# A change to a kernel

A Trainium2 kernel in raw Bass. Each change is traced through the code before it is run; then its result is given, and at the end why.

## The inputs

From the reference program:

~~~python
D_MODEL = 1024
BATCH = 1
SEQ = 256
DEPTH = 2
N_MIXERS = 3
N_ATTN_LAYERS = len(range(0, DEPTH, N_MIXERS))
N_CONV_LAYERS = len(range(1, DEPTH, N_MIXERS))
N_SGU_LAYERS = len(range(2, DEPTH, N_MIXERS))
ATTN_HEADS = 8
ATTN_HEAD_DIM = D_MODEL // (2 * ATTN_HEADS)
Q_BLOCK = 128
REL_BUCKETS = 32
REL_MAX_DIST = 128
CONV_WIDTH = 3
SGU_CHUNK = 128
SGU_GROUPS = 8
SGU_GROUP_DIM = D_MODEL // SGU_GROUPS
PEER_HEADS = 8
PEER_NKEYS = 128
PEER_EXPERTS = PEER_NKEYS * PEER_NKEYS
PEER_KEY_DIM = 256
PEER_HALF = PEER_KEY_DIM // 2
PEER_TOPK = 16
PEER_TOKEN_BLOCK = 128
EPS = 1e-6
kernel_name = "hybrid_diffattn_shortconv_gmlp_peer"
F32 = jnp.float32
_drawn_inputs = setup_inputs
def setup_inputs(seed: int = 0) -> dict:
    key = jax.random.key(seed)
    ks = iter(jax.random.split(key, 32))
    D = D_MODEL
    NA, NC, NS = N_ATTN_LAYERS, N_CONV_LAYERS, N_SGU_LAYERS
    DH = ATTN_HEAD_DIM
    def nrm(shape, scale):
        return jax.random.normal(next(ks), shape, F32) * scale
    return {
        "x": nrm((BATCH, SEQ, D), 1.0),
        "rel_bias": nrm((REL_BUCKETS, ATTN_HEADS), 0.5),
        "norm_mix": 1.0 + nrm((DEPTH, D), 0.02),
        "norm_ffn": 1.0 + nrm((DEPTH, D), 0.02),
        "attn_w_qkv": nrm((NA, D, 3 * D), D ** -0.5),
        "attn_q_gain": 1.0 + nrm((NA, DH), 0.02),
        "attn_k_gain": 1.0 + nrm((NA, DH), 0.02),
        "attn_lam_q1": nrm((NA, DH), 0.1),
        "attn_lam_k1": nrm((NA, DH), 0.1),
        "attn_lam_q2": nrm((NA, DH), 0.1),
        "attn_lam_k2": nrm((NA, DH), 0.1),
        "attn_sub_gain": 1.0 + nrm((NA, 2 * DH), 0.02),
        "attn_w_o": nrm((NA, D, D), D ** -0.5),
        "conv_w_in": nrm((NC, D, 3 * D), D ** -0.5),
        "conv_w": nrm((NC, CONV_WIDTH, D), CONV_WIDTH ** -0.5),
        "conv_w_out": nrm((NC, D, D), D ** -0.5),
        "sgu_w_in": nrm((NS, D, 2 * D), D ** -0.5),
        "sgu_v_gain": 1.0 + nrm((NS, D), 0.02),
        "sgu_w_s": nrm((NS, SGU_GROUPS, SGU_CHUNK, SGU_CHUNK), SGU_CHUNK ** -0.5),
        "sgu_b_s": 1.0 + nrm((NS, SGU_GROUPS, SGU_CHUNK), 0.02),
        "sgu_w_out": nrm((NS, D, D), D ** -0.5),
        "peer_w_q": nrm((DEPTH, D, PEER_HEADS * PEER_KEY_DIM), D ** -0.5),
        "peer_keys": nrm((DEPTH, PEER_HEADS, 2, PEER_NKEYS, PEER_HALF), PEER_HALF ** -0.5),
        "peer_u": nrm((DEPTH, PEER_EXPERTS, D), D ** -0.5),
        "peer_v": nrm((DEPTH, PEER_EXPERTS, D), 0.25),
    }
def setup_inputs(seed=0):
    import zlib
    import numpy as np
    out = dict(_drawn_inputs(seed))
    spreads = {}
    factors = {'attn_lam_q2': 2.799, 'attn_lam_k2': 5.201, 'attn_lam_k1': 2.87}
    for name, (base, spread) in spreads.items():
        noise = np.random.default_rng([zlib.crc32(name.encode()), seed]).standard_normal(out[name].shape)
        drawn = base * np.exp(spread * noise) if base else spread * noise
        out[name] = __import__('jax').numpy.asarray(drawn.astype(out[name].dtype))
    for name, factor in factors.items():
        out[name] = (out[name] * factor).astype(out[name].dtype)
    return out
~~~

## The kernel

This version passes the check below. Parts that the changes do not touch are left out, as marked.

~~~python
import math
from contextlib import ExitStack
import numpy as np
import concourse.bass as bass
from concourse import mybir
F32 = mybir.dt.float32
U32 = mybir.dt.uint32
ALU = mybir.AluOpType
ACT = mybir.ActivationFunctionType
AX = mybir.AxisListType
P = 128
D = 1024
SEQ = 256
DEPTH = 2
KT = D // P
HEADS = 8
DH = 64
BUCKETS = 32
MAX_DIST = 128
PH = 8
TOPK = 16
NKEYS = 128
EXPERTS = NKEYS * NKEYS
SLOTS = PH * TOPK
RING = 8
SPLIT = 2
WINDOWS = DEPTH * (SEQ // P)
ALL = WINDOWS * SLOTS
CHUNK = 512
EPS = 1e-6
LAM_INIT = 0.8 - 0.6 * math.exp(-0.3 * 0)
LOW = -3.0e38
MASKED = -1.0e30
# ... lines 34 to 41 left out
CONSTS = {}
# ... lines 43 to 45 left out
CONST_COLUMNS = sum(size for _, size in CONSTS.values())
def steady_of(n):
    start = (n - 1) * SLOTS
    return {name: start + at for name, at in AT[n].items()}
AT = (
# ... lines 51 to 63 left out
SECOND_HEAD = 0
FIRST_NORM = 8
LATE_RANK_PROJECT = {1: 0, 2: 25, 3: 50}
RANK_AT = {(1, 2): 133, (1, 3): 149}
HALF = KT // 2
RANK_PIECES = {(0, 1): 2, (0, 2): 2, (0, 3): 1, (1, 0): 2}
LATE_IN_PROJECT = {2: 9, 1: 17, 5: 33, 3: 41}
SHARED = {(1, "in", 0), (1, "in", 4), (1, "in", 5), (1, "out", 0), (1, "wq", 3),
          (3, "in", 2), (3, "in", 3), (3, "out", 0), (3, "out", 1), (3, "wq", 2), (3, "wq", 3)}
PARTS = 2
DEEP = KT // PARTS
WARM = 3
def pieces(n, c):
    return RANK_PIECES.get((n, c), 1)
def ranked_at(n, c):
    if (n, c) in RANK_AT:
        return RANK_AT[n, c]
    return 13 + (steady_of(n)[f"wq{c}"] if n else LATE_RANK_PROJECT[c])
def gates_from(n, c):
    return 15 // pieces(n, c) + 1
class Pool:
    def __init__(self, banks, written, read):
        self.banks, self.written, self.read = banks, written, read
        self.number = {}
    def begin(self, key):
        self.number[key] = len(self.number)
    def bank(self, key):
        return self.banks[self.number[key] % 2]
    def read_sem(self, key):
        return self.read[self.number[key] % 2]
    def written_sem(self, key):
        return self.written[self.number[key] % 2]
    def times(self, key):
        return self.number[key] // 2
def along(sides, slot):
    for side in sides:
        while side["due"] is not None and side["due"] <= slot:
            side["due"] = next(side["steps"], None)
def begun(*steps):
    return [{"steps": s, "due": 0} for s in steps]
def build(nc, consts, x_rows, x_cols, bias_rows, ffn_rows, w_qkv, w_o, conv_w_in, conv_w_out, peer_w_q, peer_keys, peer_uv, out):
    with ExitStack() as ctx:
        def sb(name, shape, dt=F32):
            return ctx.enter_context(nc.sbuf_tensor(name, shape, dt))
        def psum(name):
            return ctx.enter_context(nc.psum_tensor(name, [P, 512], F32))
        def sem(name):
            return ctx.enter_context(nc.semaphore(name))
        h = sb("h", [P, 2, D])
        xf = sb("xf", [P, 2, D])
        xT = sb("xT", [P, KT, P])
        xT1 = xf[:, 1, :].rearrange("p (k t) -> p k t", k=KT)
        const = sb("const", [P, CONST_COLUMNS])
        def of_const(name):
            at, size = CONSTS[name]
            return const[:, at:at + size]
# ... lines 120 to 176 left out
        def pool_of(name, banks=None):
            return Pool(banks or [psum(f"{name}0"), psum(f"{name}1")], [sem(f"{name}_written{i}") for i in range(2)],
                        [sem(f"{name}_read{i}") for i in range(2)])
        pp, tt, ss, ff = pool_of("pp"), pool_of("tt"), pool_of("ss"), pool_of("ff", acc)
        x_in = [sem("x_in0"), sem("x_in1")]
        x_cols_in = [sem("x_cols_in0"), sem("x_cols_in1")]
        x_first_in = sem("x_first_in")
        const_in = sem("const_in")
# ... lines 185 to 193 left out
        v_first_used = sem("v_first_used")
        x_scaled = sem("x_scaled")
        mix_scaled = sem("mix_scaled")
        ffn_scaled = sem("ffn_scaled")
# ... lines 198 to 229 left out
        STREAM = 0
# ... lines 231 to 245 left out
        def ring_at(s):
            return (2, 3, 6, 7, 4, 5, 0, 1)[s % RING]
        def slot(s):
            return ring[:, ring_at(s), :], uv_in[ring_at(s)], 16 * (s // RING + 1)
        def in_order(n):
            return sorted(range(6), key=lambda c: AT[n][f"in{c}"])
        def values_pool(n):
            return ss if n else ff
        def query_rows(n, c):
            if n == 0 and c < 3:
                return rows[:, 0:CHUNK] if c == 0 else rows[:, CHUNK:2 * CHUNK]
            return rows1[:, c % 2 * CHUNK:(c % 2 + 1) * CHUNK]
        def mixed_rows(n, c):
            if n == 0:
                return rows[:, c * CHUNK:(c + 1) * CHUNK] if c < 3 else rows1[:, 0:CHUNK]
            return rows1[:, c * CHUNK:(c + 1) * CHUNK]
        def held(n, what, c):
            return held_at[(n - 1 if (n, what, c) in SHARED else n, what, c)]
        def weights(n, what, c):
            place, before = held(n, what, c)
            return places[place].rearrange("p (k n) -> p k n", k=KT)
        def copied(eng, pool, *keys):
            for key in keys:
                eng.wait_ge(pool.read_sem(key), pool.times(key) + 1)
        def written(eng, pool, key):
            eng.wait_ge(pool.written_sem(key), pool.times(key) + 1)
        block = ctx.enter_context(nc.Block())
        @block.tensor
        def _(pe):
# ... lines 275 to 279 left out
            def wait_weights(n, what, c, k):
# ... lines 281 to 289 left out
                elif k == 0:
                    pe.wait_ge(w_in[place], 16 * (before + 1))
            def project_part(pool, n, what, c, src, ks, columns=slice(0, CHUNK), part=""):
                by_row = weights(n, what, c)
                width = columns.stop - columns.start
                key = (n, what + part, c)
                if ks[0] == 0:
                    take(pool, key)
                bank = pool.bank(key)
                for k in ks:
                    wait_weights(n, what, c, k)
                    mm = nc.tensor.matmul(bank[:, 0:width], src[:, k, :], by_row[:, k, columns], start=(k == 0), stop=(k == KT - 1))
                    if k == KT - 1:
                        mm.then_inc(pool.written_sem(key), 1)
                    elif k % DEEP == DEEP - 1 and held(n, what, c)[0] == STREAM:
                        mm.then_inc(part_used, 1)
            def project(pool, n, what, c, src, at, ks=range(KT)):
                for i, k in enumerate(ks):
                    yield at + i
                    project_part(pool, n, what, c, src, (k,))
            def transpose4(key, tiles):
                bank = take(tt, key)
# ... lines 312 to 314 left out
            def tiles(src, first, count=4):
                return [src[:, (first + j) * P:(first + j + 1) * P] for j in range(count)]
            def turn_qk(n, what, c):
                pe.wait_ge(q_normed if what == "q" else k_normed, 2 * n + c + 1)
                transpose4((n, what, c), tiles(mixed_rows(n, c if what == "q" else 2 + c), 0))
            def logits(n, pair):
                nk = (n + 1) * P
                for m in range(2):
                    key = (n, "logits", 2 * pair + m)
                    bank = take(ss, key)
                    for i in range(2):
                        mm = nc.tensor.matmul(bank[:, i * SEQ:i * SEQ + nk], qTa[m * DH:(m + 1) * DH, 2 * pair + i, :],
                                              kTh[m * DH:(m + 1) * DH, 2 * pair + i, 0:nk], start=True, stop=True)
                    mm.then_inc(ss.written_sem(key), 1)
            def turn_attention(n, c, kb):
                pe.wait_ge(attn_ready, 2 * n + c + 1)
                transpose4((n, "attn", 2 * c + kb), [attn[:, i, kb * P:(kb + 1) * P] for i in range(4)])
            def mix_values(n, c):
                copied(pe, tt, *((n, "attn", 2 * c + kb) for kb in range(n + 1)))
                for m in range(n + 1):
                    copied(pe, ff if m and c == 0 else pp, (m, "in", 4 + c))
                bank = take(values_pool(n), (n, "values", c))
                for i in range(4):
                    head = 4 * c + i
                    for kb in range(n + 1):
                        mm = nc.tensor.matmul(bank[:, i * P:(i + 1) * P], aT[:, kb, i, :],
                                              vrows[:, kb, head * P:(head + 1) * P], start=(kb == 0), stop=(kb == n))
                mm.then_inc(values_pool(n).written_sem((n, "values", c)), 1)
            def turn_y(n, c):
                pe.wait_ge(y_ready, 2 * n + c + 1)
                transpose4((n, "y", c), tiles(rows, 4 * c))
            def turn_h(n, what, c):
                if what == "f":
                    pe.wait_ge(h_ready, 2 * n + c + 1)
                else:
                    pe.wait_ge(h_finished, 2 * (n - 2) + c + 1)
                transpose4((n, what, c), tiles(h[:, n % 2, :], 4 * c))
            def turn_queries(n, c, part="", js=range(2)):
                copied(pe, pp, (n, "wq" + part, c))
                transpose4((n, "qt" + part, c), tiles(query_rows(n, c), 2 * js[0], 2 * len(js)))
            def score_keys(n, c, part="", js=range(2)):
                pe.wait_ge(keys_in, 16 * (n // 2 + 1))
                copied(pe, tt, (n, "qt" + part, c))
                key = (n, "score" + part, c)
                bank = take(ss, key)
                for j in range(2 * js[0], 2 * js[0] + 2 * len(js)):
                    mm = nc.tensor.matmul(bank[:, j * P:(j + 1) * P], qT[:, j, :], keysT[:, 4 * c + j, :], start=True, stop=True)
                mm.then_inc(ss.written_sem(key), 1)
            def front():
                low, high, every = range(4), range(4, KT), range(KT)
                pe.wait_ge(warm_ready, 1)
                for _ in range(WARM):
                    nc.tensor.matmul(acc[0][:, :], diag[:, 0, :], diag[:, 0:4, :].rearrange("p a t -> p (a t)"), start=True, stop=True)
                pe.wait_ge(const_in, 16)
                pe.wait_ge(x_scaled, 1)
                by_row = weights(0, "in", 0)
                bank = take(pp, (0, "in", 0))
                for k in every:
                    if k < 3:
                        pe.wait_ge(w_first_in[k], 16)
                    if k == 4:
                        pe.wait_ge(x_scaled, 2)
                        pe.wait_ge(w_first_in[3], 16)
                    if k == 6:
                        pe.wait_ge(w_in[4], 16)
                    mm = nc.tensor.matmul(bank[:, :], xT[:, k, :], by_row[:, k, :], start=(k == 0), stop=(k == KT - 1))
                mm.then_inc(pp.written_sem((0, "in", 0)), 1)
                project_part(pp, 0, "in", 2, xT, every)
                project_part(pp, 0, "in", 1, xT, every)
                turn_qk(0, "q", 0)
                turn_qk(0, "k", 0)
                project_part(pp, 0, "in", 3, xT, range(0, 3))
                copied(pe, tt, (0, "q", 0), (0, "k", 0))
                logits(0, 0)
                project_part(pp, 0, "in", 3, xT, range(3, 6))
                logits(0, 1)
                project_part(pp, 0, "in", 3, xT, range(6, KT))
                turn_qk(0, "q", 1)
                project_part(pp, 0, "in", 4, xT, every)
                turn_qk(0, "k", 1)
                project_part(pp, 0, "in", 5, xT, range(0, 2))
                copied(pe, tt, (0, "q", 1), (0, "k", 1))
                logits(0, 2)
                turn_attention(0, 0, 0)
                project_part(pp, 0, "in", 5, xT, range(2, 3))
                logits(0, 3)
                mix_values(0, 0)
                project_part(pp, 0, "in", 5, xT, range(3, KT))
                turn_y(0, 0)
                copied(pe, tt, (0, "y", 0))
                project_part(pp, 0, "out", 0, yT, range(0, 2))
                turn_attention(0, 1, 0)
                project_part(pp, 0, "out", 0, yT, range(2, 3))
                mix_values(0, 1)
                project_part(pp, 0, "out", 0, yT, range(3, 4))
                project_part(pp, 0, "out", 1, yT, low)
                turn_y(0, 1)
                copied(pe, tt, (0, "y", 1))
                project_part(pp, 0, "out", 0, yT, high)
                project_part(pp, 0, "out", 1, yT, range(4, 6))
                turn_h(0, "f", 0)
                project_part(pp, 0, "out", 1, yT, range(6, KT))
                copied(pe, tt, (0, "f", 0))
                project_part(pp, 0, "wq", 0, xT, low, slice(0, 256), "a")
                turn_h(0, "f", 1)
                copied(pe, tt, (0, "f", 1))
                project_part(pp, 0, "wq", 0, xT, high, slice(0, 256), "a")
                pe.wait_ge(x_scaled, 3)
                project_part(ff, 1, "in", 0, xT1, range(0, 1))
                turn_queries(0, 0, "a", range(0, 1))
                project_part(ff, 1, "in", 0, xT1, range(1, 2))
                score_keys(0, 0, "a", range(0, 1))
                project_part(pp, 0, "wq", 0, xT, every, slice(256, 512), "b")
                project_part(ff, 1, "in", 0, xT1, range(2, 4))
                turn_queries(0, 0, "b", range(1, 2))
                project_part(ff, 1, "in", 0, xT1, range(4, 6))
                score_keys(0, 0, "b", range(1, 2))
                project_part(ff, 1, "in", 0, xT1, range(6, KT))
                project_part(ff, 1, "in", 4, xT1, every)
            def rank(n, c, at):
                if n and c == 0:
                    for half in range(2):
                        yield at + HALF * half
                        copied(pe, tt, (n, "f", half))
                        yield from project(pp, n, "wq", c, xT, at + HALF * half, range(HALF * half, HALF * (half + 1)))
                else:
                    yield from project(pp, n, "wq", c, xT, at)
                yield at + 10
                turn_queries(n, c)
                yield at + 12
                score_keys(n, c)
            def late(c):
                yield from rank(0, c, LATE_RANK_PROJECT[c])
            def late_input(c):
                yield from project(pp, 1, "in", c, xT1, LATE_IN_PROJECT[c])
            def turn_late(what, c):
                yield steady_of(1)[f"{what}{c}"]
                turn_qk(1, what, c)
            def attention(c):
                at = steady_of(1)
                for pair in (2 * c, 2 * c + 1):
                    yield at[f"logits{c}"] + 2 * (pair - 2 * c)
                    if pair == 2 * c:
                        copied(pe, tt, (1, "q", c), (1, "k", c))
                    logits(1, pair)
                for kb in range(2):
                    yield at[f"turn{c}"] + kb
                    turn_attention(1, c, kb)
                yield at[f"values{c}"]
                mix_values(1, c)
            def turn_mixed(c):
                yield steady_of(1)[f"y{c}"]
                turn_y(1, c)
            def output(n):
                at = steady_of(n)
                for half in range(2):
                    for c in range(2):
                        yield at[f"out{c}{half}"]
                        if c == 0 and n == 1:
                            copied(pe, tt, (1, "y", half))
                        elif c == 0:
                            pe.wait_ge(yT_ready, 2 * (n - 2) + half + 1)
                        yield from project(pp, n, "out", c, yT, at[f"out{c}{half}"], range(HALF * half, HALF * (half + 1)))
            def turn_output(n):
                at = steady_of(n)
                for c in range(2):
                    yield at[f"f{c}"]
                    turn_h(n, "f", c)
            def experts(n, c):
                yield from rank(n, c, steady_of(n)[f"wq{c}"])
            def gated_input(n):
                at = steady_of(n)
                for c in range(2):
                    yield at["x"] + c
                    turn_h(n, "x", c)
                for i, c in enumerate(in_order(n)):
                    for half in range(2):
                        yield at[f"in{c}"] + HALF * half
                        if i == 0:
                            copied(pe, tt, (n, "x", half))
                        yield from project(pp, n, "in", c, xTm, at[f"in{c}"] + HALF * half, range(HALF * half, HALF * (half + 1)))
            def turn_gated(n):
                at = steady_of(n)
                for what in ("z", "g"):
                    for c in range(2):
                        yield at[f"turn_{what}{c}"]
                        if what == "z":
                            pe.wait_ge(z_ready, 2 * (n - 2) + c + 1)
                        else:
                            copied(pe, pp, (n, "in", c))
                        transpose4((n, what, c), tiles(rows, 4 * c))
            def add_expert(s):
                n, k = divmod(s, SLOTS)
                if s == 0:
                    copied(pe, ff, (1, "in", 0), (1, "in", 4))
                row, _, _ = slot(s)
                pe.wait_ge(diag_ready, s + 1)
                if s >= ALL - SPLIT:
                    pe.wait_ge(v_last_in[s - ALL], 16)
# ... lines 514 to 534 left out
        def _(sp):
            def matrix_of(n, what, c):
                return {"in": in_dram[n // 2], "out": out_w_dram[n // 2], "wq": peer_w_q[n // 2]}[what][c]
            def last_reader(n, what, c):
                if (n + 1, what, c) in SHARED:
                    n = n + 1
                return n, "wqb" if (n, what, c) == (0, "wq", 0) else what, c
            def load_first():
                place, columns = places[held(0, "in", 0)[0]], matrix_of(0, "in", 0)
                sp.dma_start(xT[:, 0:4, :].rearrange("p k t -> p (k t)"), x_cols[0][:, 0:4 * P]).then_inc(x_first_in, 16)
                for k in range(2):
                    sp.dma_start(place[:, k * CHUNK:(k + 1) * CHUNK], columns[:, k * CHUNK:(k + 1) * CHUNK]).then_inc(w_first_in[k], 16)
                sp.dma_start(xT[:, 4:KT, :].rearrange("p k t -> p (k t)"), x_cols[0][:, 4 * P:]).then_inc(x_cols_in[0], 16)
                sp.dma_start(place[:, 2 * CHUNK:4 * CHUNK], columns[:, 2 * CHUNK:4 * CHUNK]).then_inc(w_first_in[2], 16)
                sp.dma_start(place[:, 4 * CHUNK:6 * CHUNK], columns[:, 4 * CHUNK:6 * CHUNK]).then_inc(w_first_in[3], 16)
# ... lines 550 to 583 left out
        def _(pool):
            for n in range(WINDOWS):
                for k in range(SLOTS):
# ... lines 587 to 593 left out
                    if s < RING:
                        if ring_at(s) < 2:
                            written(pool, ff, (1, "in", 4))
                        elif ring_at(s) < 4:
                            written(pool, pp, (0, "in", 3))
                        elif ring_at(s) < 6:
                            written(pool, ff, (1, "in", 0))
                        else:
                            written(pool, pp, (0, "wqb", 0))
# ... lines 603 to 616 left out
        def _(act):
# ... lines 618 to 626 left out
            def copy_scaled(key, dst, columns):
# ... lines 628 to 630 left out
                ins.then_inc(tt.read_sem(key), 1)
            def copy_in(pool, n, c):
                if n < 2:
                    dst = mixed_rows(n, c) if c < 4 else vrows[:, n, (c - 4) * CHUNK:(c - 3) * CHUNK]
                else:
                    dst = rows[:, c % 2 * CHUNK:(c % 2 + 1) * CHUNK]
                act.wait_ge(mix_scaled, n + 1)
                copy(pool, (n, "in", c), dst, scale_mix[:, n:n + 1])
            def copy_qk(n, what, c):
                if what == "q":
                    copy(tt, (n, "q", c), qTa[:, 4 * c:4 * c + 4, :], gains[:, 0:1])
                else:
                    copy(tt, (n, "k", c), kTh[:, 4 * c:4 * c + 4, n * P:(n + 1) * P], qk_gain[:, 1:2])
            def exponentials(n, c, first, count):
                nk = (n + 1) * P
                at = c * P if n == 0 else 0
                act.wait_ge(logit_max, 2 * n + c + 1)
                for i in range(first, first + count):
                    nc.scalar.activation(ex[:, i, at:at + nk], ex[:, i, at:at + nk], ACT.Exp, bias=mx[:, c, i:i + 1],
                                         accum_out=sums[:, c, i:i + 1]).then_inc(exps, 1)
            def copy_attention(n, c, kb):
                copy(tt, (n, "attn", 2 * c + kb), aT[:, kb, :, :])
            def copy_values(n, c):
                copy(values_pool(n), (n, "values", c), rows[:, c * CHUNK:(c + 1) * CHUNK])
            def copy_y(n, c):
                copy(tt, (n, "y", c), yT[:, 4 * c:4 * c + 4, :], gains[:, 1:2])
            def copy_f(n, c):
                if n and c == 0:
                    written(act, pp, (n - 1, "wq", 3))
                first = n // 2 * KT + 4 * c
                copy_scaled((n, "f", c), xT[:, 4 * c:4 * c + 4, :], gain_ffn[:, first:first + 4])
            def copy_queries(n, c, part="", js=range(2)):
                act.wait_ge(ffn_scaled, n + 1)
                dst = query_rows(n, c)[:, 256 * js[0]:256 * js[0] + 256 * len(js)]
                copy(pp, (n, "wq" + part, c), dst, scale_ffn[:, n:n + 1])
            def copy_turned(n, c, part="", js=range(2)):
                copy(tt, (n, "qt" + part, c), qT[:, 2 * js[0]:2 * js[0] + 2 * len(js), :])
            def copy_scores(n, c, part="", js=range(2)):
                if 4 * n + c >= 2:
                    act.wait_ge(score_used, 4 * n + c - 1)
                key = (n, "score" + part, c)
                written(act, ss, key)
                first, last = 2 * js[0], 2 * js[0] + 2 * len(js)
                src = ss.bank(key)[:, first * P:last * P].rearrange("p (a c) -> p a c", c=P)
                nc.scalar.activation(score[:, c % 2, first:last, :], src, ACT.Copy).then_inc(ss.read_sem(key), 1)
            def exponential_gates(n, c, js=range(2)):
                act.wait_ge(best_ready, PH * n + 2 * c + js[-1] + 1)
                nc.scalar.activation(best_e[:, js[0]:js[-1] + 1, :], best_e[:, js[0]:js[-1] + 1, :], ACT.Exp).then_inc(best_exp, len(js))
            def front():
                act.dma_start(const[:, :], consts).then_inc(const_in, 16)
                act.wait_ge(w_first_in[0], 16)
                act.dma_start(h[:, 0, :], x_rows[0]).then_inc(x_in[0], 16)
                act.wait_ge(w_in[5], 16)
                act.dma_start(bias[:, :, :], bias_rows).then_inc(bias_in, 16)
                act.dma_start(xT1.rearrange("p k t -> p (k t)"), x_cols[1]).then_inc(x_cols_in[1], 16)
                act.dma_start(h[:, 1, :], x_rows[1]).then_inc(x_in[1], 16)
                act.dma_start(xf[:, 0, :], ffn_rows[0:1, :].partition_broadcast(P)).then_inc(gain_in, 16)
                act.dma_start(keysT[:, :, :].rearrange("p a k -> p (a k)"), peer_keys[0]).then_inc(keys_in, 16)
                act.wait_ge(lam_sum, 2)
                nc.scalar.activation(lam_s[:, :], lam_s[:, :], ACT.Exp).then_inc(lam_exp, 1)
                copy_in(pp, 0, 0)
                copy_in(pp, 0, 2)
                copy_in(pp, 0, 1)
                act.wait_ge(gains_made, 1)
                copy_qk(0, "q", 0)
                copy_qk(0, "k", 0)
                copy_in(pp, 0, 3)
                copy_qk(0, "q", 1)
                exponentials(0, 0, 0, 8)
                copy_in(pp, 0, 4)
                copy_qk(0, "k", 1)
                copy_attention(0, 0, 0)
                copy_values(0, 0)
                exponentials(0, 1, 0, 8)
                copy_in(pp, 0, 5)
                copy_y(0, 0)
                copy_attention(0, 1, 0)
                copy_values(0, 1)
                copy_y(0, 1)
                written(act, pp, (0, "in", 5))
                copy_f(0, 0)
                copy_f(0, 1)
                copy_queries(0, 0, "a", range(0, 1))
                copy_turned(0, 0, "a", range(0, 1))
                copy_scores(0, 0, "a", range(0, 1))
                copy_queries(0, 0, "b", range(1, 2))
                copy_turned(0, 0, "b", range(1, 2))
                copy_scores(0, 0, "b", range(1, 2))
                copy_in(ff, 1, 0)
                exponential_gates(0, 0, range(0, 1))
                copy_in(ff, 1, 4)
            def rank(n, c, at):
                yield at + 8
                copy_queries(n, c)
                yield at + 10
                copy_turned(n, c)
                yield at + 12
                copy_scores(n, c)
                yield ranked_at(n, c) + gates_from(n, c)
                exponential_gates(n, c)
            def second_head():
                yield SECOND_HEAD + 6
                exponential_gates(0, 0, range(1, 2))
            def late(c):
                yield from rank(0, c, LATE_RANK_PROJECT[c])
            def late_input(c):
                yield LATE_IN_PROJECT[c] + 8
                copy_in(pp, 1, c)
            def turn_late(what, c):
                yield steady_of(1)[f"{what}{c}"] + 1
                copy_qk(1, what, c)
            def attention(c):
                at = steady_of(1)
                for half in range(2):
                    yield at[f"exp{c}"] + 2 * half
                    exponentials(1, c, 4 * half, 4)
                for kb in range(2):
                    yield at[f"turn{c}"] + kb + 1
                    copy_attention(1, c, kb)
                yield at[f"values{c}"] + 1
                copy_values(1, c)
            def turn_mixed(c):
                yield steady_of(1)[f"y{c}"] + 1
                copy_y(1, c)
            def output(n):
                at = steady_of(n)
                for c in range(2):
                    yield at[f"f{c}"] + 1
                    copy_f(n, c)
            def new_gain(n):
                yield steady_of(n)["gain"]
                if n == 1:
                    written(act, pp, (1, "in", 5))
                    written(act, pp, (1, "in", 3))
                else:
                    act.wait_ge(dot_done, SLOTS * (n - 1))
                act.dma_start(xf[:, n % 2, :], ffn_rows[n // 2:n // 2 + 1, :].partition_broadcast(P)).then_inc(gain_in, 16)
            def new_keys():
                yield steady_of(1)["wq3"] + 14
                written(act, ss, (1, "score", 3))
                act.dma_start(keysT[:, :, :].rearrange("p a k -> p (a k)"), peer_keys[1]).then_inc(keys_in, 16)
            def experts(n, c):
                yield from rank(n, c, steady_of(n)[f"wq{c}"])
            def gated_input(n):
                at = steady_of(n)
                for c in range(2):
                    yield at["x"] + c + 1
                    if c == 0 and n == 3:
                        written(act, pp, (2, "in", 1))
                    first = n // 2 * KT + 4 * c
                    copy_scaled((n, "x", c), xTm[:, 4 * c:4 * c + 4, :], gain_mix[:, first:first + 4])
                for c in in_order(n):
                    if c >= 4:
                        continue
                    yield at[f"in{c}"] + 8
                    if n == 3 and c >= 2:
                        written(act, tt, (2, "g", c - 2))
                    copy_in(pp, n, c)
            def turn_gated(n):
                at = steady_of(n)
                b = n % 2
                for c in range(2):
                    yield at[f"turn_z{c}"] + 1
                    copy(tt, (n, "z", c), zT[:, 4 * c:4 * c + 4, 2 + b * P:2 + (b + 1) * P])
            def weigh(s):
                r = s % RING
                at = s % (2 * SLOTS)
                act.wait_ge(dot_done, s + 1)
                nc.scalar.activation(gelu[:, r:r + 1], dots[:, r:r + 1], ACT.Gelu_apprx_tanh).then_inc(gelu_done, 1)
# ... lines 800 to 817 left out
        def _(dve):
            done = [0]
            def link(ins):
                done[0] += 1
                ins.then_inc(dve_step, 1)
                dve.wait_ge(dve_step, done[0])
# ... lines 824 to 836 left out
            def sum_squares(b, squares=qTa[:, :, :].rearrange("p k t -> p (k t)")):
                link(nc.vector.tensor_tensor_reduce(squares, h[:, b, :], h[:, b, :], 1.0, 0.0, ALU.mult, ALU.add, total[:, :]))
            def square_groups(src3, count, dim, sq):
                sq = sq.rearrange("p (c d) -> p c d", d=dim)
                link(nc.vector.tensor_tensor(sq, src3, src3, ALU.mult))
                link(nc.vector.tensor_reduce(stat[:, 0:count], sq, AX.X, ALU.add))
            def scale_for_mixer(n):
                if n < 2:
                    sum_squares(n, scratch[:, 0:D])
                else:
                    sum_squares(n % 2)
                yield
                rsqrt_of_mean(1, D, scale_mix[:, n:n + 1])
                dve.sem_inc(mix_scaled, 1)
            def scale_columns(dst, b, first, last):
                gain = gain_mix[:, first:last].unsqueeze(2).to_broadcast([P, last - first, P])
                link(nc.vector.tensor_tensor(dst[:, first:last, :], dst[:, first:last, :], gain, ALU.mult))
                dve.sem_inc(x_scaled, 1)
            def prepare_gains():
                link(nc.vector.tensor_scalar(gains[:, 0:1], qk_gain[:, 0:1], DH ** -0.5, None, ALU.mult))
                link(nc.vector.tensor_scalar(gains[:, 1:2], sub_gain, 1.0 - LAM_INIT, None, ALU.mult))
                dve.sem_inc(gains_made, 1)
                for i in range(2):
                    pair = lam4[:, 2 * i, :]
                    link(nc.vector.tensor_tensor(pair, pair, lam4[:, 2 * i + 1, :], ALU.mult))
                    link(nc.vector.tensor_reduce(lam_s[:, i:i + 1], pair, AX.X, ALU.add))
                    dve.sem_inc(lam_sum, 1)
            def prepare_lambda():
                dve.wait_ge(lam_exp, 1)
                link(nc.vector.tensor_tensor(neg_lam[:, :], lam_s[:, 1:2], lam_s[:, 0:1], ALU.subtract))
                link(nc.vector.tensor_scalar(neg_lam[:, :], neg_lam[:, :], -LAM_INIT, None, ALU.add))
            def norm_qk(pool, n, c):
                copied(dve, pool, (n, "in", c))
                src = mixed_rows(n, c).rearrange("p (c d) -> p c d", d=DH)
                if (n, c) == (1, 3):
                    written(dve, tt, (1, "attn", 1))
                square_groups(src, 8, DH, scratch[:, 0:CHUNK])
                yield
                rsqrt_of_mean(8, DH, root[:, 0:8])
                yield
                link(nc.vector.tensor_tensor(src, src, root[:, 0:8].unsqueeze(2).to_broadcast([P, 8, DH]), ALU.mult))
                dve.sem_inc(q_normed if c < 2 else k_normed, 1)
            def add_bias(n, bank_no):
                nk = (n + 1) * P
                first_key = SEQ - nk
                key = (n, "logits", bank_no)
                pair, m = divmod(bank_no, 2)
                c = pair // 2
                at = c * P if n == 0 else 0
                written(dve, ss, key)
                src = ss.bank(key)[:, :].rearrange("p (i k) -> p i k", i=2)[:, :, 0:nk]
                row = 4 * (pair % 2) + m
                link(nc.vector.tensor_tensor(ex[:, row:row + 3:2, at:at + nk], src,
                                             bias[:, 2 * pair:2 * pair + 2, first_key:first_key + nk], ALU.add))
                dve.sem_inc(ss.read_sem(key), 1)
            def negative_max(n, c):
                nk = (n + 1) * P
                at = c * P if n == 0 else 0
                link(nc.vector.tensor_reduce(mx[:, c, :], ex[:, :, at:at + nk], AX.X, ALU.max))
                link(nc.vector.tensor_scalar(mx[:, c, :], mx[:, c, :], -1.0, None, ALU.mult))
                dve.sem_inc(logit_max, 1)
            def difference(n, c):
                nk = (n + 1) * P
                at = c * P if n == 0 else 0
                dve.wait_ge(exps, 8 * (2 * n + c + 1))
                link(nc.vector.reciprocal(sums[:, c, :], sums[:, c, :]))
                second = sums[:, c, :].rearrange("p (i m) -> p i m", m=2)[:, :, 1]
                link(nc.vector.tensor_scalar(second, second, neg_lam[:, 0:1], None, ALU.mult))
                for i in range(4):
                    ins = nc.vector.tensor_scalar(ex[:, 2 * i + 1, at:at + nk], ex[:, 2 * i + 1, at:at + nk], sums[:, c, 2 * i + 1:2 * i + 2], None, ALU.mult)
                link(ins)
                yield
                if c:
                    written(dve, tt, (n, "attn", 2 * (c - 1) + n))
                for i in range(4):
                    ins = nc.vector.scalar_tensor_tensor(out=attn[:, i, 0:nk], in0=ex[:, 2 * i, at:at + nk], scalar=sums[:, c, 2 * i:2 * i + 1],
                                                         in1=ex[:, 2 * i + 1, at:at + nk], op0=ALU.mult, op1=ALU.add)
                link(ins)
                dve.sem_inc(attn_ready, 1)
            def norm_values(n, c):
                copied(dve, values_pool(n), (n, "values", c))
                o3 = rows[:, c * CHUNK:(c + 1) * CHUNK].rearrange("p (h d) -> p h d", h=4)
                if n:
                    written(dve, tt, (n, "attn", 2 * c + 1))
                square_groups(o3, 4, P, scratch[:, D + CHUNK:2 * D] if n == 0 else scratch[:, 0:CHUNK])
                yield
                rsqrt_of_mean(4, P, root[:, 0:4])
                yield
                link(nc.vector.tensor_tensor(o3, o3, root[:, 0:4].unsqueeze(2).to_broadcast([P, 4, P]), ALU.mult))
                dve.sem_inc(y_ready, 1)
            def add_output(n, c):
                key = (n, "out", c)
                written(dve, pp, key)
                hh = h[:, n % 2, c * CHUNK:(c + 1) * CHUNK]
                link(nc.vector.tensor_tensor(hh, hh, pp.bank(key)[:, :], ALU.add))
                dve.sem_inc(pp.read_sem(key), 1)
                dve.sem_inc(h_ready, 1)
# ... lines 934 to 992 left out
                                                    op0=ALU.mult, op1=ALU.add))
                at = n % 2 * SLOTS + (2 * c + j0) * TOPK
                size = (j1 - j0) * TOPK
                link(nc.vector.tensor_scalar(idx[:, at:at + size], idx_f[:, j0:j1, :].rearrange("p j k -> p (j k)"),
                                             float(n // 2 * EXPERTS), None, ALU.add))
                if (n, c) == (WINDOWS - 1, 3):
                    for half in range(2):
                        link(nc.vector.tensor_scalar(idx_last[:, half, :], idx_f[:, 1, TOPK - SPLIT:TOPK], 2.0, float(2 * (n // 2) * EXPERTS + half),
                                                     ALU.mult, ALU.add))
                dve.sem_inc(idx_ready, j1 - j0)
                pair = best[:, 2 * c + j0:2 * c + j1, :]
                link(nc.vector.tensor_tensor(best_e[:, j0:j1, :], pair, pair[:, :, 0:1].to_broadcast([P, j1 - j0, TOPK]), ALU.subtract))
                dve.sem_inc(best_ready, j1 - j0)
            def first_head():
                half = TOPK // 2
                copied(dve, ss, (0, "scorea", 0))
                rows2 = [score[:, 0, j, :] for j in range(2)]
                whole(top8(rows2, [top[:, k, 0:half] for k in range(2)], [top_i[:, k, 0:half] for k in range(2)]))
                link(nc.vector.tensor_copy(top_f[:, 0:2, 0:half], top_i[:, 0:2, 0:half]))
                few = pick[:, 48:52, :].rearrange("p a c -> p (a c)")
                shape = [P, half, half]
                link(nc.vector.tensor_tensor(few.rearrange("p (a c) -> p a c", c=half), top[:, 0, 0:half].unsqueeze(2).to_broadcast(shape),
                                             top[:, 1, 0:half].unsqueeze(1).to_broadcast(shape), ALU.add))
                whole(top8([few], [best[:, 0, 0:half]], [pos[:, 0, 0:half]]))
                first_indices(0, half, 3)
                for j in range(2):
                    ins = nc.vector.match_replace(rows2[j], top[:, j, 0:half], rows2[j], LOW)
                link(ins)
                whole(top8(rows2, [top[:, k, half:TOPK] for k in range(2)], [top_i[:, k, half:TOPK] for k in range(2)]))
                link(nc.vector.tensor_copy(top_f[:, 0:2, half:TOPK], top_i[:, 0:2, half:TOPK]))
                shape = [P, TOPK, TOPK]
                link(nc.vector.tensor_tensor(cand[:, 0, :, :], top[:, 0, :].unsqueeze(2).to_broadcast(shape),
                                             top[:, 1, :].unsqueeze(1).to_broadcast(shape), ALU.add))
                flat = cand[:, 0, :, :].rearrange("p a c -> p (a c)")
                link(nc.vector.match_replace(flat, best[:, 0, 0:half], flat, LOW))
                whole(top8([flat], [best[:, 0, half:TOPK]], [pos[:, 0, half:TOPK]]))
                first_indices(half, TOPK, 4)
                link(nc.vector.tensor_tensor(best_e[:, 0, :], best[:, 0, :], best[:, 0, 0:1].to_broadcast([P, TOPK]), ALU.subtract))
                dve.sem_inc(best_ready, 1)
            def first_indices(first, last, bits):
                span = 1 << bits
                count = last - first
                where = pos[:, 0, first:last]
                link(nc.vector.tensor_scalar(pos2[:, 0, 0, 0:count], where, bits, None, ALU.logical_shift_right))
                link(nc.vector.tensor_scalar(pos2[:, 0, 1, 0:count], where, span - 1, None, ALU.bitwise_and))
                link(nc.vector.tensor_copy(pos_f[:, 0, :, 0:count], pos2[:, 0, :, 0:count]))
                shape = [P, 2, count, span]
                hot = pick[:, 32:48, 0:span].rearrange("p (h k) a -> p h k a", h=2)
                link(nc.vector.tensor_tensor(hot, pos_f[:, 0, :, 0:count].unsqueeze(3).to_broadcast(shape),
                                             iota[:, 0:span].unsqueeze(1).unsqueeze(1).to_broadcast(shape), ALU.is_equal))
                link(nc.vector.tensor_tensor(hot, hot, top_f[:, 0:2, 0:span].unsqueeze(2).to_broadcast(shape), ALU.mult))
                link(nc.vector.tensor_reduce(row_f[:, 0, :, 0:count], hot, AX.X, ALU.add))
                link(nc.vector.scalar_tensor_tensor(out=idx_f[:, 0, 0:count], in0=row_f[:, 0, 0, 0:count], scalar=float(NKEYS),
                                                    in1=row_f[:, 0, 1, 0:count], op0=ALU.mult, op1=ALU.add))
                link(nc.vector.tensor_copy(idx[:, first:last], idx_f[:, 0, 0:count]))
                dve.sem_inc(idx_ready, 1)
            def gate_values(n, c, js=range(2)):
                j0, j1 = js[0], js[-1] + 1
                at = n % 2 * SLOTS + (2 * c + j0) * TOPK
                size = (j1 - j0) * TOPK
                dve.wait_ge(best_exp, PH * n + 2 * c + j1)
                link(nc.vector.tensor_reduce(best_s[:, j0:j1], best_e[:, j0:j1, :], AX.X, ALU.add))
                link(nc.vector.reciprocal(best_s[:, j0:j1], best_s[:, j0:j1]))
                g3 = gates[:, at:at + size].rearrange("p (h k) -> p h k", k=TOPK)
                link(nc.vector.tensor_tensor(g3, best_e[:, j0:j1, :], best_s[:, j0:j1].unsqueeze(2).to_broadcast([P, j1 - j0, TOPK]), ALU.mult))
            def whole(steps):
                for _ in steps:
                    pass
            def paced(steps, at, per_slot):
                for i, _ in enumerate(steps):
                    if i % per_slot == per_slot - 1:
                        yield at + (i + 1) // per_slot
            def front():
                link(nc.vector.memset(diag[:, 0:4, :], 0.0))
                dve.sem_inc(warm_ready, 1)
                dve.wait_ge(const_in, 16)
                dve.wait_ge(x_first_in, 16)
                scale_columns(xT, 0, 0, 4)
                dve.wait_ge(x_cols_in[0], 16)
                scale_columns(xT, 0, 4, KT)
                dve.wait_ge(x_in[0], 16)
                whole(scale_for_mixer(0))
                prepare_gains()
                whole(norm_qk(pp, 0, 0))
                prepare_lambda()
                whole(norm_qk(pp, 0, 2))
                whole(norm_qk(pp, 0, 1))
                dve.wait_ge(bias_in, 16)
                for bank_no in range(4):
                    add_bias(0, bank_no)
                negative_max(0, 0)
                whole(norm_qk(pp, 0, 3))
                whole(difference(0, 0))
                for bank_no in range(4, 8):
                    add_bias(0, bank_no)
                negative_max(0, 1)
                whole(norm_values(0, 0))
                whole(difference(0, 1))
                whole(norm_values(0, 1))
                dve.wait_ge(x_cols_in[1], 16)
                scale_columns(xT1, 1, 0, KT)
                dve.wait_ge(x_in[1], 16)
                whole(scale_for_mixer(1))
                add_output(0, 0)
                add_output(0, 1)
                whole(scale_for_experts(0))
                expert_rows(0)
                first_head()
                gate_values(0, 0, range(0, 1))
            def first_norm():
                yield FIRST_NORM
                yield from paced(norm_qk(ff, 1, 0), FIRST_NORM, 1)
            def second_head():
                yield SECOND_HEAD
                yield from paced(ranked(0, 0, "b", range(1, 2)), SECOND_HEAD, 3)
                yield SECOND_HEAD + 7
                gate_values(0, 0, range(1, 2))
            def late(c):
                at = ranked_at(0, c)
                yield at
                yield from paced(ranked(0, c), at, pieces(0, c))
                yield at + gates_from(0, c) + 1
                gate_values(0, c)
            def late_input(c):
                at = LATE_IN_PROJECT[c] + 9
                yield at
                yield from paced(norm_qk(pp, 1, c), at, 1)
            def attention(c):
                at = steady_of(1)
                for i in range(4):
                    yield at[f"bias{c}"] + i
                    add_bias(1, 4 * c + i)
                yield at[f"max{c}"]
                negative_max(1, c)
                yield at[f"diff{c}"]
                yield from paced(difference(1, c), at[f"diff{c}"], 1)
                yield at[f"norm{c}"]
                yield from paced(norm_values(1, c), at[f"norm{c}"], 1)
            def output(n):
                at = steady_of(n)
                for c in range(2):
                    yield at[f"h{c}"]
                    add_output(n, c)
                yield at["scale"]
                yield from paced(scale_for_experts(n), at["scale"], 1)
                yield at["scale"] + 3
                expert_rows(n)
            def experts(n, c):
                at = ranked_at(n, c)
                yield at
                yield from paced(ranked(n, c), at, pieces(n, c))
                yield at + gates_from(n, c) + 1
                gate_values(n, c)
            def gated_input(n):
                at = steady_of(n)
                yield at["x"] + 4
                yield from paced(scale_for_mixer(n), at["x"] + 4, 1)
                if n == 2:
                    yield at["x"] + 7
                    link(nc.vector.memset(zT[:, :, 0:2], 0.0))
                for c in range(2):
                    yield at[f"z{c}"]
                    copied(dve, pp, (n, "in", 2 + c))
                    key = (n, "in", 4 + c)
                    written(dve, pp, key)
                    part = rows[:, c * CHUNK:(c + 1) * CHUNK]
                    link(nc.vector.scalar_tensor_tensor(out=part, in0=pp.bank(key)[:, :], scalar=scale_mix[:, n:n + 1], in1=part,
                                                        op0=ALU.mult, op1=ALU.mult))
                    dve.sem_inc(pp.read_sem(key), 1)
                    dve.sem_inc(z_ready, 1)
            def convolve(n):
                at = steady_of(n)
                b = n % 2
                for c in range(2):
                    for w in range(3):
                        yield at[f"conv{c}"] + w
                        if w == 0:
                            copied(dve, tt, (n, "z", c))
                        for k in range(4 * c, 4 * c + 4):
                            z = zT[:, k, b * P + w:b * P + w + P]
                            tap = taps[:, w * KT + k:w * KT + k + 1]
# ... lines 1174 to 1215 left out
def in_chunks(matrix):
    layers, _, columns = matrix.shape
    return matrix.reshape(layers, KT, P, columns // CHUNK, CHUNK).transpose(0, 3, 2, 1, 4).reshape(
        layers, columns // CHUNK, P, KT * CHUNK)
def in_columns(rows):
    return rows.reshape(-1, rows.shape[-1] // P, P).transpose(2, 0, 1).reshape(P, -1)
def laid_out(inputs):
# ... lines 1223 to 1225 left out
    parts = dict(ident=np.eye(P, dtype=np.float32), iota=np.tile(np.arange(TOPK, dtype=np.float32), (P, 1)),
# ... lines 1227 to 1229 left out
                 lam=np.tile(np.concatenate([inputs[f"attn_lam_{name}"][0] for name in ("q1", "k1", "q2", "k2")]), (P, 1)))
# ... lines 1231 to 1238 left out
def kernel(**inputs):
# ... lines 1240 to 1243 left out
    for name, a in laid_out({name: np.asarray(a) for name, a in inputs.items()}).items():
        a = np.ascontiguousarray(a)
        arrays[f"in_{name}_dram"] = a
        args.append(nc.dram_tensor(f"in_{name}_dram", a.shape, mybir.dt.from_np(a.dtype), kind="ExternalInput").ap())
    out = nc.dram_tensor("out_0_dram", (1, SEQ, D), F32, kind="ExternalOutput").ap()
# ... lines 1249 to 1252 left out
~~~

## The check

Each version is built for the chip and then run in the instruction-level simulator with its race detector on. The run must end, and the outputs must be finite and agree with the reference within bounds. A version can fail by a data race, a semaphore race, a deadlock, NaN or inf, wrong values, a read of memory that it has not written, or a refusal by the build. The simulator fills memory that was never written with NaN and refuses most reads of bytes that still belong to an earlier tile.

## Change 1, to the kernel above

~~~diff
--- before.py
+++ after.py
@@ -400,7 +400,10 @@
                 logits(0, 3)
                 mix_values(0, 0)
                 project_part(pp, 0, "in", 5, xT, range(3, KT))
+                pe.wait_ge(x_scaled, 3)
+                project_part(ff, 1, "in", 0, xT1, range(0, 2))
                 turn_y(0, 0)
+                project_part(ff, 1, "in", 0, xT1, range(2, 3))
                 copied(pe, tt, (0, "y", 0))
                 project_part(pp, 0, "out", 0, yT, range(0, 2))
                 turn_attention(0, 1, 0)
@@ -408,7 +411,9 @@
                 mix_values(0, 1)
                 project_part(pp, 0, "out", 0, yT, range(3, 4))
                 project_part(pp, 0, "out", 1, yT, low)
+                project_part(ff, 1, "in", 0, xT1, range(3, 4))
                 turn_y(0, 1)
+                project_part(ff, 1, "in", 0, xT1, range(4, 5))
                 copied(pe, tt, (0, "y", 1))
                 project_part(pp, 0, "out", 0, yT, high)
                 project_part(pp, 0, "out", 1, yT, range(4, 6))
@@ -417,20 +422,19 @@
                 copied(pe, tt, (0, "f", 0))
                 project_part(pp, 0, "wq", 0, xT, low, slice(0, 256), "a")
                 turn_h(0, "f", 1)
+                project_part(ff, 1, "in", 0, xT1, range(5, 6))
                 copied(pe, tt, (0, "f", 1))
                 project_part(pp, 0, "wq", 0, xT, high, slice(0, 256), "a")
-                pe.wait_ge(x_scaled, 3)
-                project_part(ff, 1, "in", 0, xT1, range(0, 1))
+                project_part(ff, 1, "in", 0, xT1, range(6, 7))
                 turn_queries(0, 0, "a", range(0, 1))
-                project_part(ff, 1, "in", 0, xT1, range(1, 2))
+                project_part(ff, 1, "in", 0, xT1, range(7, KT))
                 score_keys(0, 0, "a", range(0, 1))
                 project_part(pp, 0, "wq", 0, xT, every, slice(256, 512), "b")
-                project_part(ff, 1, "in", 0, xT1, range(2, 4))
+                project_part(ff, 1, "in", 4, xT1, range(0, 2))
                 turn_queries(0, 0, "b", range(1, 2))
-                project_part(ff, 1, "in", 0, xT1, range(4, 6))
+                project_part(ff, 1, "in", 4, xT1, range(2, 4))
                 score_keys(0, 0, "b", range(1, 2))
-                project_part(ff, 1, "in", 0, xT1, range(6, KT))
-                project_part(ff, 1, "in", 4, xT1, every)
+                project_part(ff, 1, "in", 4, xT1, range(4, KT))
             def rank(n, c, at):
                 if n and c == 0:
                     for half in range(2):
@@ -1073,6 +1077,8 @@
                 dve.wait_ge(x_in[0], 16)
                 whole(scale_for_mixer(0))
                 prepare_gains()
+                dve.wait_ge(x_cols_in[1], 16)
+                scale_columns(xT1, 1, 0, KT)
                 whole(norm_qk(pp, 0, 0))
                 prepare_lambda()
                 whole(norm_qk(pp, 0, 2))
@@ -1089,8 +1095,6 @@
                 whole(norm_values(0, 0))
                 whole(difference(0, 1))
                 whole(norm_values(0, 1))
-                dve.wait_ge(x_cols_in[1], 16)
-                scale_columns(xT1, 1, 0, KT)
                 dve.wait_ge(x_in[1], 16)
                 whole(scale_for_mixer(1))
                 add_output(0, 0)
~~~

### Trace

1. The diff, hunk by hunk.
 - PE `front()`, after `mix_values(0, 0)` and (0,"in",5): adds `pe.wait_ge(x_scaled, 3)`, then (1,"in",0) k 0-1 on pool `ff` from `xT1`, and k 2 after `turn_y(0, 0)`.
 - PE, around `turn_y(0, 1)`: adds k 3 and k 4 of (1,"in",0). `mix_values(0, 1)`, also on `ff`, now comes after the first k of that group.
 - PE, around the (0,"wq",0) halves: k 5, 6 and 7 of (1,"in",0) are placed. The old `x_scaled` wait goes. (1,"in",4) is split into k 0-1, 2-3 and 4-7, and its k 0 now precedes `turn_queries(0, 0, "b", ...)`.
 - DVE `front()`: the `x_cols_in[1]` wait and `scale_columns(xT1, 1, 0, KT)` move from after `whole(norm_values(0, 1))` to after `prepare_gains()`.

2. DVE move. `scale_columns` increments `x_scaled` once per call. In DVE order the calls are `xT` 0-3, `xT` 4-7, then `xT1`, giving values 1, 2, 3. PE waits for 1, 2 and 3 keep their meaning. `gain_mix` belongs to `const`, and `dve.wait_ge(const_in, 16)` already stands before the first call.

3. Can the earlier `x_cols_in[1]` wait block DVE for ever? ACT issues that load in `front()` after `w_first_in[0]` and `w_in[5]`, before `act.wait_ge(lam_sum, 2)` and before `copy_in(pp, 0, 0)`. The next DVE step, `norm_qk(pp, 0, 0)`, needs `copy_in(pp, 0, 0)`, so it already depended on ACT passing that point. `lam_sum` reaches 2 inside `prepare_gains()`, before the new wait. No cycle arises here.

4. `xT1` bytes. `xT1` is `xf[:, 1, :]`. Printed writers are the `x_cols[1]` DMA, `scale_columns`, and `new_gain(1)` in the steady part, which waits for (1,"in",5) and (1,"in",3). The first new PE read follows `pe.wait_ge(x_scaled, 3)`. The read is ordered after both early writes.

5. Weights for the early reads. `SHARED` holds (1,"in",0) and (1,"in",4), so `held` maps them to the places of (0,"in",0) and (0,"in",4). Both were already consumed by PE earlier in `front()`. On the Pool side, `written(pool, ff, (1, "in", 0))` and `written(pool, ff, (1, "in", 4))` name the window-1 reader, so overwriting waits for the later use. The body of `wait_weights` is partly left out, but the `k == 0` branch waits for the same load already met.

6. Pool numbering. `Pool.begin` gives `self.number[key] = len(self.number)`. The bank is `number % 2` and the use count is `number // 2`. The body of `take` is left out; no printed line calls `begin`, and each group calls `take(pool, key)` on its first matmul. The printed interface fits only one reuse protocol: number the key at its take, then wait for `read_sem` to reach `times(key)`. `copied` waits for `times + 1`, the matching read of that same key.

7. `ff` order before the change, in PE order: (0,"values",0) = 0, (0,"values",1) = 1, (1,"in",0) = 2, (1,"in",4) = 3. Banks are 0, 1, 0, 1. The take of (1,"in",4) then waits for the read of (0,"values",1), which ACT does early.

8. `ff` order after the change:
 - (0,"values",0): number 0, bank 0, times 0.
 - (1,"in",0): number 1, bank 1, times 0, no wait on a reader.
 - (0,"values",1): number 2, bank 0, times 1. It waits for `read[0] >= 1`, from `copy_values(0, 0)`.
 - (1,"in",4): number 3, bank 1, times 1. It waits for `read[1] >= 1`, which only `copy_in(ff, 1, 0)` supplies.

9. Does the take of (0,"values",1) hang? ACT reaches `copy_values(0, 0)` after `copy_attention(0, 0, 0)`. PE issued `turn_attention(0, 0, 0)` and `mix_values(0, 0)` before this point, and `copy_in(pp, 0, 4)` and `copy_qk(0, "k", 1)` before them depend on PE work already issued. `read[0]` reaches 1 and PE goes on.

10. Is the open group (1,"in",0) disturbed in its bank? It accumulates in bank 1 with `start` only at k 0, and `mix_values(0, 1)` starts groups in bank 0. The Trainium skill's PSUM page says a first matmul clears bits of its own 2 KiB bank only. Partial sums survive.

11. The take of (1,"in",4). PE order is now: (0,"wqb",0) project, `project_part(ff, 1, "in", 4, xT1, range(0, 2))`, `turn_queries(0, 0, "b", ...)`, k 2-3, `score_keys(0, 0, "b", ...)`, k 4-7. The first of these takes number 3 and waits for `read[1] >= 1`.
 ACT order is `copy_queries(0, 0, "b", ...)`, `copy_turned(0, 0, "b", ...)`, `copy_scores(0, 0, "b", ...)`, `copy_in(ff, 1, 0)`.
 Can ACT reach `copy_in(ff, 1, 0)` while PE waits? `copy_queries` "b" can run, since the "wqb" projection is already issued. `copy_turned` reads the `tt` bank of (0,"qtb",0), which is written by `transpose4` in `turn_queries(0, 0, "b", ...)`, behind PE's wait. ACT, whose queue is strict FIFO by the Trainium skill's TensorE page, stays there. `copy_scores` "b" also does a printed `written(act, ss, key)` whose increment comes from `score_keys` "b", again behind the PE wait.
 The cycle is PE take of (1,"in",4) → ACT `copy_in(ff, 1, 0)` → ACT `copy_turned`/`copy_scores` "b" → PE `turn_queries`/`score_keys` "b" → the same PE take.

12. Could another increment of `read[1]` free PE? The printed `ff` reads are `copy_values(0, c)`, `copy_in(ff, 1, 0)` and `copy_in(ff, 1, 4)`. The values keys are numbers 0 and 2, both on `read[0]`. `copy_in(ff, 1, 4)` is later still. None frees it. Steady-part work comes after `front()` on both engines.

13. Could numbers be fixed in advance, keeping the old banks? Then (1,"in",4) would wait for (0,"values",1) and the change would run. No printed line lists keys for `ff` beforehand, while `begin` numbers by arrival and `take` is the only unseen call made exactly once per key. The reading of step 6 stands, with that small reserve.

14. Remaining places. The Pool engine waits `written(pool, ff, (1, "in", 0))` and (1,"in",4) use the new numbers, namely `written[1] >= 1` and `>= 2`. Both would be consistent if the kernel reached them. The `pp`, `tt` and `ss` take orders are unchanged.

15. Weighing. The data side of the change appears ordered: `x_scaled` covers `xT1`, and the banks of open groups are separate. Moving (1,"in",0) ahead of (0,"values",1) puts (1,"in",0) and (1,"in",4) in the same `ff` bank, and the early start of (1,"in",4) then waits on an ACT copy that itself sits behind two PE steps not yet issued. That cycle would be met on every schedule, with no earlier fault found, so a deadlock is the forecast.

Verdict before the run: it deadlocks (chance of passing: 7 in 100).

### Result

The version deadlocked.

~~~text
DeadlockException: Deadlock detected!
simulate(): machine quiescent with 10 timeline(s) still parked — deadlock:
  Core 0: ACT waits for PE, PE waits for ACT.
  Core 0: ACT is stuck at I-4983 (Activation, kernel.py:630): tt_written1 (Sem105) is 5 and must be >= 6. PE I-291 (Matmult, kernel.py:313) would add 1, but comes 5 instructions after I-285, where PE is stuck; 21 more instructions would add to it.
  Core 0: PE is stuck at I-285 (EventSemaphore, just before kernel.py:301): ff_read1 (Sem115) is 0 and must be >= 1. ACT I-4988 (Activation, kernel.py:630) would add 1, but comes 3 instructions after I-4983, where ACT is stuck; 1 more instruction would add to it.
  Core 0: DVE is stuck at I-9350 (TensorReduce, kernel.py:1058): best_exp (Sem162) is 0 and must be >= 1. ACT I-4990 (Activation, kernel.py:682) would add 1, but comes 4 instructions after I-4983, where ACT is stuck; 16 more instructions would add to it.
  Core 0: PL is stuck at I-2831 (RegisterMove, just before kernel.py:612): ff_written1 (Sem113) is 1 and must be >= 2. PE I-302 (Matmult, kernel.py:301) would add 1, but comes 14 instructions after I-285, where PE is stuck.
  Core 0: SP is stuck at I-2701 (DMACopy, ke
~~~

## Trying a fix

Step 11 found it: PE at I-285 needs ff_read1 >= 1 from ACT I-4988, `copy_in(ff, 1, 0)`, while ACT at I-4983, `copy_turned` "b", needs tt_written1 >= 6 from PE I-291. That copy must precede `copy_turned` "b"; its projection is issued earlier, so the change's matmul placement stays.

~~~diff
--- before.py
+++ after.py
@@ -719,7 +719,7 @@
                 copy_scores(0, 0, "a", range(0, 1))
                 copy_queries(0, 0, "b", range(1, 2))
+                copy_in(ff, 1, 0)
                 copy_turned(0, 0, "b", range(1, 2))
                 copy_scores(0, 0, "b", range(1, 2))
-                copy_in(ff, 1, 0)
                 exponential_gates(0, 0, range(0, 1))
                 copy_in(ff, 1, 4)
~~~

PE issues k 7 of (1,"in",0) and all of "wqb" before its blocked take, so ACT can finish both copies and free `ff` bank 1. `mix_scaled` 2 precedes `add_output(0, 0)` on DVE, so it is already met. The copy now writes `rows1[:, 0:CHUNK]` earlier; its window-0 uses precede `copy_qk(0, "k", 1)`. A left-out alias or a fault hidden behind the deadlock remains the risk, but a pass is likelier. Chance of passing: 88 in 100.

The patched version passed the check.

The run confirms that copying (1,"in",0) before `copy_turned(0, 0, "b", ...)` ends the deadlock and exposes no second fault; the patched version was not run on a chip. The patch cures the fault and keeps every line of the change. It gives up only ACT's old order: `copy_turned` and `copy_scores` "b" now come after that copy. "must precede" holds only with the new matmul placement kept; taking (1,"in",4) after `score_keys(0, 0, "b", ...)` on PE would also break the cycle, but would undo those lines.

## Why change 1 failed

The rule comes from the code (`number % 2`, `number // 2`) and the message: a take in a two-bank pool waits for the copy of the key two numbers before it. In the earlier kernel (1,"in",0) was number 2, so number 3 waited only for the copy of (0,"values",1), and it was taken after `score_keys(0, 0, "b", ...)`. The waits are real semaphore waits, so a chip would hang too (not run).

The trace in hindsight. Steps 11 and 12 decided it, and they hold. Step 4's list of printed writers is short: `new_gain(n)` with n = 3 also fills `xf[:, 1, :]`, but only after its `dot_done` wait, so the early reads are not affected. Steps 6 and 8 inferred the body of `take` and numbering by arrival from the printed interface. The message settles the doubt of step 13: `ff_read1` still at 0 excludes the old banks, where the values copy would have raised it. Step 5 rested partly on left-out lines of `wait_weights`; the failing run got past the reads for (1,"in",0) without a report, but stopped before those for (1,"in",4), which only the patched version reached. Step 14's value for Pool, `written[1] >= 2` for (1,"in",4), matches `ff_written1` 1 of 2.

To carry over. When the take of a key is moved in a two-bank pool numbered by order of taking, renumber every key whose place in that order changes, find which copy now frees each bank, and check that the copying engine reaches it without needing work that the taking engine issues after its wait.
